# A change to a kernel

A Trainium2 kernel in raw Bass. Each change is traced through the code before it is run; then its result is given, and at the end why.

## The inputs

From the reference program:

~~~python
D_MODEL = 1024
BATCH = 1
SEQ = 256
DEPTH = 2
DEC_BATCH = 1
DEC_SEQ = 64
PAST_LEN = 128
CHUNK = 64
Q_BLOCK = 128
HEAD_DIM = 64
MIX_WIDTH = D_MODEL
H_MEM = 4
MEM_WIDTH = H_MEM * HEAD_DIM
SELF_WIDTH = MIX_WIDTH - MEM_WIDTH
H_A = SELF_WIDTH // (2 * HEAD_DIM)
H_B = SELF_WIDTH // HEAD_DIM
N_MEM = 256
N_BUCKETS = 32
REL_MAX_DIST = 128
D_FF = ((8 * D_MODEL // 3 + 127) // 128) * 128
N_A = DEPTH // 2
N_B = DEPTH - N_A
EPS = 1e-6
NEG_INF = -1e30
SCALE = HEAD_DIM ** -0.5
kernel_name = 'yoco_diff_fox_streaming_step'
~~~

The reference program's inputs, by name, type and shape:

~~~text
x_prompt: float32 [1, 256, 1024]
x_sample: float32 [1, 64, 1024]
mem_prompt: float32 [1, 256, 1024]
cache_a_k: float32 [1, 1, 128, 6, 2, 64]
cache_a_v: float32 [1, 1, 128, 6, 128]
cache_b_k: float32 [1, 128, 12, 64]
cache_b_v: float32 [1, 128, 12, 64]
cache_b_logf: float32 [1, 128, 12]
cache_mem_k: float32 [2, 1, 256, 4, 64]
cache_mem_v: float32 [2, 1, 256, 4, 64]
rel_table: float32 [32, 6]
g_ffn1: float32 [2, 1024]
w_ffn1_in: float32 [2, 1024, 5632]
w_ffn1_out: float32 [2, 2816, 1024]
g_attn: float32 [2, 1024]
g_ffn2: float32 [2, 1024]
w_ffn2_in: float32 [2, 1024, 5632]
w_ffn2_out: float32 [2, 2816, 1024]
w_out: float32 [2, 1024, 1024]
g_mem: float32 [2, 1024]
w_mkv: float32 [2, 1024, 512]
g_qm: float32 [2, 64]
g_km: float32 [2, 64]
w_in_a: float32 [1, 1024, 2560]
g_qa: float32 [1, 64]
g_ka: float32 [1, 64]
lam_q1: float32 [1, 64]
lam_k1: float32 [1, 64]
lam_q2: float32 [1, 64]
lam_k2: float32 [1, 64]
g_sub: float32 [1, 128]
w_in_b: float32 [1, 1024, 1024]
g_qb: float32 [1, 64]
g_kv: float32 [1024]
w_kv: float32 [1024, 1548]
b_f: float32 [12]
g_kb: float32 [64]
~~~

## The kernel

This version passes the check below. Parts that the changes do not touch are left out, as marked.

~~~python
import math
from contextlib import ExitStack
import concourse.bass as bass
import numpy as np
from concourse import mybir
F32 = mybir.dt.float32
F32R = mybir.dt.float32r
ALU = mybir.AluOpType
ACT = mybir.ActivationFunctionType
AX = mybir.AxisListType
P = 128
D = 1024
KD = D // P
D_FF = 2816
KF = D_FF // P
ROWS_P, ROWS_S, PAST, N_MEM = 256, 64, 128, 256
R = ROWS_P + ROWS_S
HD = 64
H_A, H_B, H_MEM = 6, 12, 4
N_BUCKETS = 32
EPS = 1e-6
SCALE = HD ** -0.5
NEG = -1e30
LAM_INIT = 0.8 - 0.6 * math.exp(-0.3 * 0)
BLK = KD * 256
BLK_OUT = (KF // 2) * P
NREL = ROWS_P + P - 1
GAIN = {n: KD * i for i, n in enumerate(
    ["mem0", "mem1", "ffn1_0", "attn_0", "ffn2_0", "kv", "ffn1_1", "attn_1", "ffn2_1"])}
# ... lines 30 to 37 stand in the diff
PAIR0, TILE0, XN0 = {}, {}, {}
_n = _t = _x = 0
for _name, _pairs, _tiles, _xs in STAGES:
    PAIR0[_name], TILE0[_name], XN0[_name] = _n, _t, _x
    _n, _t, _x = _n + _pairs, _t + _tiles, _x + _xs
NEXT = {a[0]: b[0] for a, b in zip(STAGES, STAGES[1:])}
# ... lines 44 to 50 stand in the diff
AUX0["mkv1"] = AUX0["mkv0"] + 2 + 2
AUX0["pa_q"] = AUX0["mkv1"] + 2 + 2
# ... lines 53 to 61 left out
def offsets(sizes):
    at, table = 0, {}
    for name, n in sizes:
        table[name] = (at, n)
        at += n
    return table, at
EARLY_AT, EARLY = offsets([("gain", NGAIN), ("ones_d", 1), ("eps", 1), ("ident", P)])
SELECT_AT, SELECT = offsets([("selq", 14 + P), ("selo", 15 + P), ("spread", 8 * P)])
LATE_AT, LATE = offsets([("causal", 256), ("zero", 1), ("bf", H_B), ("clf", H_B)])
# ... lines 71 to 98 left out
def encoder_kernel(nc, a):
    ctx = ExitStack()
    with ctx:
        def sb(name, shape, dt=F32, where=ctx):
            return where.enter_context(nc.sbuf_tensor(name, shape, dt))
        def sem(name):
            return ctx.enter_context(nc.semaphore(name))
        raw = [sb(f"raw{s}", [P, BLK]) for s in range(2)]
# ... lines 107 to 112 left out
        xhi = sb("xhi", [P, KD, R], F32R)
# ... lines 114 to 123 left out
        qk = sb("qk", [P, 14, R])
        vT = sb("vT", [P, 6, R])
# ... lines 126 to 131 stand in the diff
            turns = sb("turns", [P, DEC + DEC_HI], F32R, region)
# ... lines 133 to 144 stand in the diff
            hid = sb("hid", [P, 2, R], F32, region)
            lz = sb("lz", [P, 3, H_B], F32, region)
# ... lines 147 to 152 left out
        idd = sb("idd", [P, HD])
        sb("pad", [P, 1344])
# ... lines 155 to 166 stand in the diff
        ssum = sb("ssum", [P, R])
        r = sb("r", [P, R])
# ... lines 169 to 172 left out
        gsub = sb("gsub", [P, 1])
        lam = sb("lam", [P, 4])
# ... lines 175 to 178 left out
        lf8 = sb("lf8", [P, 4, H_B])
# ... lines 180 to 182 left out
        scratch = nc.dram_tensor("bias_scratch", [64, H_A, NREL + 1], F32, kind="Internal").ap()
        banks = [ctx.enter_context(nc.psum_tensor(f"bank{i}", [P, 512], F32)) for i in range(6)]
# ... lines 185 to 190 left out
        ident, gain, ones_d, epsc = (part(early, EARLY_AT, n) for n in ("ident", "gain", "ones_d", "eps"))
        selq, selo, spread = (part(select, SELECT_AT, n) for n in ("selq", "selo", "spread"))
        causal, zero, bfb, clf = (part(late, LATE_AT, n) for n in ("causal", "zero", "bf", "clf"))
# ... lines 194 to 197 left out
        landed = [sem(f"landed{s}") for s in range(2)]
        hi_ready = [sem(f"hi_ready{s}") for s in range(2)]
        lo_ready = [sem(f"lo_ready{s}") for s in range(2)]
        half_used = sem("half_used")
        acc_ready = sem("acc_ready")
        acc_free = sem("acc_free")
# ... lines 204 to 250 left out
        lam_sum = sem("lam_sum")
        lam_exp = sem("lam_exp")
# ... lines 253 to 264 stand in the diff
        d_scratch = sem("d_scratch")
        d_bias = sem("d_bias")
# ... lines 267 to 269 left out
        CONST = 16 * len(const_loads)
        weights = {"mkv0": a["w_mkv"][0:2], "mkv1": a["w_mkv"][2:4], "pa": a["w_in_a"], "pb": a["w_in_b"],
# ... lines 272 to 278 left out
        def _(sp):
            def load_pair(stage, i, n):
                size = block_size(stage)
                for s in range(2):
                    if not isinstance(n, int) or n >= 1:
                        sp.wait_ge(lo_ready[s], n)
                    sp.dma_start(raw[s][:, 0:size].unsqueeze(1),
                                 weights[stage][bass.ds(2 * i + s, 1)].rearrange("o p m -> p o m")
                                 ).then_inc(landed[s], 16)
            def load_stage(stage, first=0, end=None):
                end = end or dict((q[0], q[1]) for q in STAGES)[stage]
                if end - first > 1:
                    with sp.Fori(first, end) as i:
                        load_pair(stage, i, PAIR0[stage] + i)
                else:
                    load_pair(stage, first, PAIR0[stage] + first)
            stores = [0]
# ... lines 296 to 320 stand in the diff
            store(a["o_akT"].rearrange("(k p) r -> p k r", p=P), qk[:, 6:12])
            store(a["o_avT"].rearrange("(k p) r -> p k r", p=P), vT[:])
            load_stage("in1")
            sp.wait_ge(av_done, NU)
            sp.dma_start(ckT[:], a["cbkT"].rearrange("(k p) r -> p k r", p=P)).then_inc(d_cache_b, 16)
            sp.dma_start(cv[:], a["cbv"]).then_inc(d_cache_b, 16)
            sp.dma_start(cmk[:], a["cmkT"][1].rearrange("(k p) r -> p k r", p=P)).then_inc(d_cache_b, 16)
            sp.dma_start(cmv[:], a["cmv"][1].rearrange("(k p) r -> p k r", p=P)).then_inc(d_cache_b, 16)
# ... lines 329 to 352 left out
        def _(pe):
# ... lines 354 to 388 left out
            def head_broadcast(hn, f0, w, tiles=None):
                idx, s_n, _ = HNORM[hn]
                pe.wait_ge(hr_ready, idx + 1)
                for j in range(s_n) if tiles is None else tiles:
                    wait_aux(f0 + j)
                    mm(aux[(f0 + j) % 2][:, 0:w], pair_of(j)[0:64], rs[:, 0:w], start=True, stop=True
                       ).then_inc(aux_ready, 1)
            def turn_values(f0, src, tiles, chunks):
                f = f0
                for lo, n in chunks:
                    for v0 in range(0, tiles, 4):
                        wait_aux(f)
                        for v in range(v0, min(v0 + 4, tiles)):
                            last = nc.tensor.transpose(aux[f % 2][0:n, (v - v0) * P:(v - v0 + 1) * P],
                                                       src[:, v, lo:lo + n], ident[:])
                        last.then_inc(aux_ready, 1)
                        f += 1
                return f
            def projection(stage, w, groups, tiles, xin=(xhi, xlo), norm_at=0, after=None):
# ... lines 408 to 421 stand in the diff
                            ).then_inc(acc_ready, 1)
                    if j == norm_at and stage in NORM:
# ... lines 424 to 429 left out
            def ffn_in(stage, stats=None, tail=None):
                n0, t0, x0 = PAIR0[stage], TILE0[stage], XN0[stage]
# ... lines 432 to 443 stand in the diff
                                ).then_inc(acc_ready, 1)
                        if first and j == 0 and stage in NORM:
# ... lines 446 to 449 left out
                if tail:
                    body(1, False)
                    body(2, False, tail)
                    with pe.Fori(0, 4) as i:
                        body(2 * i + 3, False)
                        body(2 * i + 4, False)
                else:
# ... lines 457 to 463 stand in the diff
                    for q in range(2):
                        for slot in range(2):
                            pe.wait_ge(lo_ready[slot], n0 + 2 * i + q + 1)
                            if slot == 0:
                                wait_acc(t0 + 2 * i + q, 2)
# ... lines 469 to 472 left out
                            last = product(banks[q][:, 0:R], slot, 0, P,
                                           range(slot * (KF // 2), KF), KF // 2,
# ... lines 475 to 483 stand in the diff
                    if i >= len(units):
# ... lines 485 to 488 left out
                    for n, (c, b, at, _, keys) in enumerate(unit["segs"]):
                        first = n == 0 or unit["segs"][n - 1][1] != b
# ... lines 491 to 592 left out
            def mix_out(stage, layer):
# ... lines 594 to 601 left out
                for j in range(8):
                    pair, slot, col = j // 4, (j // 2) % 2, j % 2
# ... lines 604 to 609 left out
                    for n, k in enumerate(range(KD)):
# ... lines 611 to 615 left out
                        mm(acc, wh, mixlo[:, k, :], start=False, stop=False)
                        last = mm(acc, wl, mixhi[:, k, :], start=False, stop=n == 7)
# ... lines 618 to 644 stand in the diff
            projection("pa", R, [("pa_q", 0, 2), ("pa_k", 6, 3)], 20, after=after_pa)
            pe.wait_ge(acc_free, TILE0["pa"] + 20)
            turn_values(AUX0["pa_v"], vT, 6, V_CHUNKS)
            head_broadcast("pa_k", AUX0["pa_k"], R)
            pe.wait_ge(aux_free, AUX0["kv"])
            pe.wait_ge(d_cache_a, 64)
# ... lines 651 to 664 left out
            def tail_kv(j):
                f = AUX0["kv"] + 1 + 6
                if j == 0:
                    pe.wait_ge(acc_free, TILE0["kv"] + 12)
                    turn_values(AUX0["kv"] + 1, vT, 6, V_CHUNKS)
                if j != 1:
                    return
                wait_aux(f)
                for c, lo in enumerate((0, 128, 192)):
                    last = nc.tensor.transpose(aux[f % 2][:, 16 * c:16 * c + H_B], zT[:, lo:lo + P],
                                               ident[0:H_B, 0:H_B])
                last.then_inc(aux_ready, 1)
                head_broadcast("kv", f + 1, R)
# ... lines 678 to 713 left out
        def _(act):
# ... lines 715 to 718 left out
            def split_hi(slot, n, size, used_sem, used):
                act.wait_ge(landed[slot], 16 * n + 16)
                if used_sem is not None:
                    act.wait_ge(used_sem, used)
                nc.scalar.activation(whi[slot][:, 0:size], raw[slot][:, 0:size], ACT.Copy
                                     ).then_inc(hi_ready[slot], 1)
# ... lines 725 to 739 left out
            def head_root(hn, w, **tmp):
                idx, s_n, s0 = HNORM[hn]
                if hn == "sub":
                    act.wait_ge(sub_stat, s_n)
                else:
                    nc.scalar.preload_act_table_set("natural_log_exp_and_others")
                    act.wait_ge(hstat, s0 + s_n)
                inverse_root(HS[0:64, 0:w], 64, w, hr_ready, idx + 1, **tmp)
# ... lines 748 to 752 left out
            def input_hi(src, dst, gname, k):
                nc.scalar.activation(dst, src, ACT.Identity,
                                     scale=gain[:, GAIN[gname] + k:GAIN[gname] + k + 1]).then_inc(xn_hi, 1)
            def stream_square(g, k, src, w):
                if g or k >= 2:
                    act.wait_ge(ssum_step, KD * g + k - 1)
                nc.scalar.activation(sq[:, k % 2, 0:w], src, ACT.Square).then_inc(sq_ready, 1)
            def projection(stage, w, groups, tiles, dst, roots_at, late_split=False, early_split=False,
# ... lines 761 to 767 left out
                for j in range(tiles):
                    pair, slot, col = j // 4, (j // 2) % 2, j % 2
                    if col == 1 and not (late_split and j == tiles - 1) and not (early_split and j == 1):
                        size = BLK if pair < tiles // 4 - 1 else nxt
                        split_hi(slot, n0 + pair + 1, size, acc_ready, t0 + j + 1)
                    for hn, first in groups:
                        if 0 <= j - first < HNORM[hn][1]:
                            act.wait_ge(acc_free, t0 + j + 1)
                            head_square(hn, j - first, dst(j), w)
                    if j in roots_at:
# ... lines 778 to 794 stand in the diff
                            split_hi(1, n0 + i + 1, BLK if size is None else size, acc_ready, t0 + 4 * i + 4)
                        act.wait_ge(hid_ready, m0 + 2 * i + c + 1)
# ... lines 797 to 815 stand in the diff
                        d = 2 * i + q
# ... lines 817 to 819 left out
                        if xn:
                            act.wait_ge(ssum_step, KD * NORM[xn] + d - 1)
                            act.wait_ge(acc_free, t0 + d + 1)
# ... lines 823 to 826 left out
                            nc.scalar.activation(sq[:, q, :], x[:, bass.ds(d, 1), :].rearrange("p o r -> p (o r)"),
# ... lines 828 to 835 stand in the diff
                for j in range(8):
                    pair, slot, col = j // 4, (j // 2) % 2, j % 2
                    act.wait_ge(acc_free, t0 + j + 1)
# ... lines 839 to 896 left out
                out_hi(len(units) - 1)
# ... lines 898 to 929 stand in the diff
            mix_out("wo0", 0, "ffn2_0", "in1")
# ... lines 931 to 934 left out
            act.wait_ge(acc_ready, TILE0["kv"])
            nc.scalar.activation(wf_hi[:], wf[:], ACT.Copy).then_inc(wf_hi_ready, 1)
            projection("kv", R, [("kv", 0)], 12, lambda j: kbT[:, j, :], {7: "kv"})
            act.wait_ge(aux_ready, AUX0["kv"] + 1)
            for k in range(KD):
                input_hi(x[:, k, :], xhi[:, k, :], "ffn1_1", k)
            def tail_kv():
                act.wait_ge(lf_step, 1)
                nc.scalar.preload_act_table_set("natural_log_exp_and_others")
                nc.scalar.activation(lt[:, 1], lt[:, 0], ACT.Exp, scale=-1.0).then_inc(lf_act, 1)
                act.wait_ge(lf_step, 2)
# ... lines 946 to 952 stand in the diff
                    return
# ... lines 954 to 959 left out
            projection("pb", R, [("pb_q", 0), ("pb_m", 6)], 8, lambda j: qk[:, j, :], {6: "pb_q"}, True,
                       after=decays_hi)
# ... lines 962 to 967 left out
        def _(dve):
            tt, stt, ts = nc.vector.tensor_tensor, nc.vector.scalar_tensor_tensor, nc.vector.tensor_scalar
            chain = [0]
            def link(ins):
                ins.then_inc(dve_chain, 1)
                chain[0] += 1
                dve.wait_ge(dve_chain, chain[0])
            def f32(t):
                return t.bitcast(F32)
            def split_lo(slot, n, size):
                dve.wait_ge(hi_ready[slot], n + 1)
                tt(wlo[slot][:, 0:size], raw[slot][:, 0:size], f32(whi[slot][:, 0:size]), ALU.subtract
                   ).then_inc(lo_ready[slot], 1)
# ... lines 981 to 992 left out
            def head_root(hn, w, tmp=(rt0, rt1, rt2)):
                idx = HNORM[hn][0]
                if idx:
                    dve.wait_ge(aux_ready, HEAD_READ[hn])
                v, t0_ = newton(HS[0:64, 0:w], 64, w, tmp)
                val = tmp[1]
                link(tt(val[0:64, 0:w], v, t0_, ALU.mult))
                link(nc.vector.tensor_copy(rs[:, 0:w], val[0:64, 0:w]))
                tt(rs[32:64, 0:w], val[32:64, 0:w], f32(rs[32:64, 0:w]), ALU.subtract).then_inc(hr_ready, 1)
            def head_scale(hn, f0, dst, g, w, tiles=None):
                for j in range(HNORM[hn][1]) if tiles is None else tiles:
                    dve.wait_ge(aux_ready, f0 + j + 1)
                    stt(out=dst(j), in0=dst(j), scalar=g(j), in1=aux[(f0 + j) % 2][:, 0:w],
                        op0=ALU.mult, op1=ALU.mult).then_inc(aux_free, 1)
# ... lines 1007 to 1013 left out
            def take_values(f0, tiles, chunks, dst):
                f = f0
                for c, (_, n) in enumerate(chunks):
                    for v0 in range(0, tiles, 4):
                        m = min(4, tiles - v0) * P
                        dve.wait_ge(aux_ready, f + 1)
                        nc.vector.tensor_copy(dst(c)[0:n, v0 * P:v0 * P + m], aux[f % 2][0:n, 0:m]
                                              ).then_inc(aux_free, 1)
                        f += 1
                return f
# ... lines 1024 to 1026 left out
            def inputs_lo(stage, gname, src, w, lo=xlo, hi=xhi, tiles=range(KD)):
                for k in tiles:
                    dve.wait_ge(xn_hi, XN0[stage] + k + 1)
                    input_lo(src(k), GAIN[gname] + k, k, w, lo, hi)
            def projection(stage, w, normed, tiles, dst, vdst, roots_at, late_split=False, after=None,
                           early_split=False):
                n0, t0 = PAIR0[stage], TILE0[stage]
# ... lines 1034 to 1038 left out
                for j in range(tiles):
                    pair, slot, col = j // 4, (j // 2) % 2, j % 2
                    dve.wait_ge(acc_ready, t0 + j + 1)
                    tt(dst(j) if j < normed else vdst(j - normed), banks[(t0 + j) % 4][:, 0:w], r[:, 0:w],
                       ALU.mult).then_inc(acc_free, 1)
                    if col == 1 and not (late_split and j == tiles - 1) and not (early_split and j == 1):
                        split_lo(slot, n0 + pair + 1, BLK if pair < tiles // 4 - 1 else nxt)
                    if j in roots_at:
# ... lines 1047 to 1062 stand in the diff
                        dve.wait_ge(acc_free, t0 + 4 * i + c + 3)
                        dve.wait_ge(silu_out, m0 + 2 * i + c + 1)
                        tt(hid[:, c, :], up[:, c, :], silu[:, c, :], ALU.mult).then_inc(hid_ready, 1)
                        if c == 1:
                            split_lo(1, n0 + i + 1, size)
# ... lines 1068 to 1085 stand in the diff
                        d = 2 * i + q
                        nsz = BLK_OUT if (size is None or q == 0) else size
                        if nsz:
                            split_lo(0, n0 + d + 1, nsz)
                        dve.wait_ge(acc_ready, t0 + d + 1)
                        xd = x[:, bass.ds(d, 1), :]
                        stt(out=xd, in0=banks[q][:, 0:R].unsqueeze(1), scalar=0.5, in1=xd,
                            op0=ALU.mult, op1=ALU.add).then_inc(acc_free, 1)
                        if xn:
                            dve.wait_ge(xn_hi, XN0[xn] + d + 1)
                            stt(out=xlo[:, bass.ds(d, 1), :], in0=xd, scalar=gain[:, bass.ds(GAIN[gname] + d, 1)],
                                in1=f32(xhi[:, bass.ds(d, 1), :]), op0=ALU.mult, op1=ALU.subtract
# ... lines 1098 to 1105 stand in the diff
                for j in range(8):
                    pair, slot, col = j // 4, (j // 2) % 2, j % 2
                    dve.wait_ge(acc_ready, t0 + j + 1)
                    tt(x[:, j, :], banks[(t0 + j) % 4][:, 0:R], x[:, j, :], ALU.add).then_inc(acc_free, 1)
                    dve.wait_ge(xn_hi, XN0[xn] + j + 1)
# ... lines 1111 to 1113 left out
            def attention(layer, after_first):
# ... lines 1115 to 1198 left out
                for i in range(len(units)):
# ... lines 1200 to 1206 left out
                    out_tile(i)
                    if layer == 0 and i == 7:
# ... lines 1209 to 1255 stand in the diff
                    if 6 <= t < 12:
                        head_scale(hn, AUX0[hn], lambda j: qk[:, first + j, :], lambda j: hgain("ka"), R, [j])
# ... lines 1258 to 1277 left out
            def tail_kv():
# ... lines 1279 to 1304 left out
                link(nc.vector.memset(lf8[0:64, 2, :], 0.0))
# ... lines 1306 to 1312 stand in the diff
                    return
# ... lines 1314 to 1334 left out
        def _(pool):
            def add_squares(g, w):
                for k in range(KD):
                    s = KD * g + k
                    pool.wait_ge(sq_ready, s + 1)
                    if k == 0:
                        if g >= 1:
                            pool.wait_ge(ms_ready, g)
                        nc.gpsimd.tensor_copy(ssum[:, 0:w], sq[:, 0, 0:w]).then_inc(ssum_step, 1)
                    else:
                        pool.wait_ge(ssum_step, s)
                        nc.gpsimd.tensor_tensor(ssum[:, 0:w], ssum[:, 0:w], sq[:, k % 2, 0:w], ALU.add
                                                ).then_inc(ssum_step, 1)
# ... lines 1348 to 1365 left out
            def attention(layer):
                units, u0 = UNITS[layer], NU * layer
                def normalise(i):
# ... lines 1369 to 1373 left out
                    for bank in range(0 if unit["kind"] == "diff" else 1, 2):
                        own = [n for n, seg in enumerate(unit["segs"]) if seg[1] == bank]
                        pool.wait_ge(rc_ready, 2 * u + bank + 1 if u < 6 else u + 7)
                        if unit["kind"] == "diff":
                            n0, n1 = own[0], own[-1] + 1
                            last = nc.gpsimd.tensor_tensor(
# ... lines 1380 to 1400 left out
                def sub_tiles_lo(tiles):
                    for t in tiles:
                        pool.wait_ge(sub_hi, t + 1)
                        nc.gpsimd.tensor_tensor(mixlo[:, t, :], out_tile_of(t), mixhi[:, t, :].bitcast(F32),
                                                ALU.subtract).then_inc(sub_lo, 1)
# ... lines 1406 to 1409 left out
                        out_lo(i - 1)
# ... lines 1411 to 1426 stand in the diff
                pool.dma_start(bias8[64 * half:64 * half + 64], shifted).then_inc(d_bias, 16)
            add_squares(2, R)
            pool.wait_ge(acc_ready, TILE0["pa"])
# ... lines 1430 to 1432 left out
            pool.wait_ge(acc_ready, TILE0["pa"] + 20)
# ... lines 1434 to 1467 left out
    col = np.arange(256)
# ... lines 1469 to 1481 left out
    hot = np.zeros((N_BUCKETS, NREL + 1), f)
    rel = np.arange(NREL) - 255
    hot[_t5_bucket(rel), np.arange(NREL)] = 1.0
# ... lines 1485 to 1516 left out
    o["gain"] = np.concatenate([c.reshape(KD, P).T for c in cols] + [np.tile(h, 2)[:, None] for h in heads]
                               + [a["g_sub"][0][:, None]], axis=1)
# ... lines 1519 to 1529 left out
    for name, table in (("early", EARLY_AT), ("select", SELECT_AT), ("late", LATE_AT)):
# ... lines 1531 to 1555 left out
~~~

## The check

Each version is built for the chip and then run in the instruction-level simulator with its race detector on. The run must end, and the outputs must be finite and agree with the reference within bounds. A version can fail by a data race, a semaphore race, a deadlock, NaN or inf, wrong values, a read of memory that it has not written, or a refusal by the build. The simulator fills memory that was never written with NaN and refuses most reads of bytes that still belong to an earlier tile.

## Change 1, to the kernel above

~~~diff
--- before.py
+++ after.py
@@ -30,8 +30,7 @@
 HGAIN = {n: 9 * KD + i for i, n in enumerate(
     ["qa", "ka", "qm0", "qm1", "km0", "km1", "qb", "kb", "sub"])}
 NGAIN = 9 * KD + 9
-STAGES = [("mkv0", 1, 4, KD), ("mkv1", 1, 4, KD),
-          ("in0", 11, 44, KD), ("out0", 8, 8, 0), ("pa", 5, 20, KD), ("wo0", 2, 8, 0),
+STAGES = [("in0", 11, 44, KD), ("mkv0", 1, 4, KD), ("mkv1", 1, 4, KD), ("out0", 8, 8, 0), ("pa", 5, 20, KD), ("wo0", 2, 8, 0),
           ("in1", 11, 44, KD), ("out1", 8, 8, 0), ("kv", 3, 12, KD),
           ("in2", 11, 44, KD), ("out2", 8, 8, 0), ("pb", 2, 8, KD), ("wo1", 2, 8, 0),
           ("in3", 11, 44, KD), ("out3", 8, 8, 0)]
@@ -44,7 +43,7 @@
 KIND = {"mkv": BLK, "in": BLK, "out": BLK_OUT, "pa": BLK, "pb": BLK, "wo": BLK, "kv": BLK}
 def block_size(stage):
     return KIND[stage.rstrip("0123456789")]
-NORM = {"mkv0": 0, "in0": 1, "pa": 2, "in1": 3, "kv": 4, "pb": 5, "in3": 6}
+NORM = {"in0": 0, "mkv0": 1, "pa": 2, "in1": 3, "kv": 4, "pb": 5, "in3": 6}
 HNORM = {"mkv0": (0, 2, 0), "mkv1": (1, 2, 2), "pa_q": (2, 6, 4), "pa_k": (3, 8, 10), "sub": (4, 6, None),
          "kv": (5, 6, 18), "pb_q": (6, 6, 24), "pb_m": (7, 2, 30)}
 AUX0 = {"mkv0": 0}
@@ -126,6 +125,7 @@
         mixhi = sb("mixhi", [P, KD, R], F32R)
         mixlo = sb("mixlo", [P, KD, R], F32R)
         with ExitStack() as region:
+            sb("beneath", [P, 8 * R], F32, region)
             memt = sb("memt", [P, KD, N_MEM], F32, region)
         with ExitStack() as region:
             sb("under", [P, 4 * 640], F32, region)
@@ -133,12 +133,6 @@
         qz = sb("qz", [P, 8, 5, P])
         rt0, rt1, rt2 = sb("rt0", [P, R]), sb("rt1", [P, R]), sb("rt2", [P, R])
         with ExitStack() as region:
-            with ExitStack() as start:
-                hot = sb("hot", [N_BUCKETS, NREL + 1], F32, start)
-                table = sb("table", [N_BUCKETS, H_A], F32, start)
-                trel = sb("trel", [H_A, NREL + 1], F32, start)
-                lamv = sb("lamv", [P, 4, HD], F32, start)
-                lamt = sb("lamt", [P, 2, HD], F32, start)
             gate = sb("gate", [P, 2, R], F32, region)
             silu = sb("silu", [P, 2, R], F32, region)
             up = sb("up", [P, 2, R], F32, region)
@@ -155,12 +149,23 @@
         hsq_hi = sb("hsq_hi", [P, 2, R], F32R)
         hsq_lo = sb("hsq_lo", [P, 2, R], F32R)
         with ExitStack() as region:
+            memhi = sb("memhi", [P, KD, N_MEM], F32R, region)
+            memlo = sb("memlo", [P, KD, N_MEM], F32R, region)
+        with ExitStack() as region:
             bias8 = sb("bias8", [P, H_A, 256], F32, region)
         kbT = sb("kbT", [P, 6, R])
         vrow = sb("vrow", [P, 3, 768])
+        with ExitStack() as region:
+            vmT = sb("vmT", [P, 4, N_MEM], F32, region)
         ckT = sb("ckT", [P, 6, PAST])
         cv = sb("cv", [P, 768])
         kmT = sb("kmT", [P, 2, 2, N_MEM])
+        with ExitStack() as region:
+            hot = sb("hot", [N_BUCKETS, NREL + 1], F32, region)
+            table = sb("table", [N_BUCKETS, H_A], F32, region)
+            trel = sb("trel", [H_A, NREL + 1], F32, region)
+            lamv = sb("lamv", [P, 4, HD], F32, region)
+            lamt = sb("lamt", [P, 2, HD], F32, region)
         vm = sb("vm", [P, 2, 2, N_MEM])
         cmk = sb("cmk", [P, 2, N_MEM])
         cmv = sb("cmv", [P, 2, N_MEM])
@@ -253,12 +258,12 @@
         trel_ready = sem("trel_ready")
         bias_in = sem("bias_in")
         dve_chain = sem("dve_chain")
-        d_mem = [sem(f"d_mem{q}") for q in range(4)]
+        d_mem = sem("d_mem")
         d_piece = [sem(f"d_piece{q}") for q in range(3)]
         piece_hi = sem("piece_hi")
         piece_lo = sem("piece_lo")
         d_early = sem("d_early")
-        d_x = sem("d_x")
+        d_x = [sem(f"d_x{q}") for q in range(4)]
         d_const = sem("d_const")
         d_cache_a = sem("d_cache_a")
         d_cache_b = sem("d_cache_b")
@@ -296,25 +301,28 @@
             def store(dst, src):
                 sp.dma_start(dst, src).then_inc(d_out, 16)
                 stores[0] += 1
-            mem_v = a["memT"].rearrange("(k p) r -> p k r", p=P)
+            x_v = a["xT"].rearrange("(k p) r -> p k r", p=P)
             for q in range(4):
-                sp.dma_start(raw[0][:, 512 * q:512 * (q + 1)], a["w_mkv"][0][:, 512 * q:512 * (q + 1)]
+                sp.dma_start(x[:, 2 * q:2 * q + 2], x_v[:, 2 * q:2 * q + 2]).then_inc(d_x[q], 16)
+                sp.dma_start(raw[0][:, 512 * q:512 * (q + 1)], weights["in0"][0][:, 512 * q:512 * (q + 1)]
                              ).then_inc(d_piece[q] if q < 3 else landed[0], 16)
-                sp.dma_start(memt[:, 2 * q:2 * q + 2], mem_v[:, 2 * q:2 * q + 2]).then_inc(d_mem[q], 16)
-            sp.dma_start(raw[1][:], a["w_mkv"][1]).then_inc(landed[1], 16)
+            sp.dma_start(raw[1][:], weights["in0"][1]).then_inc(landed[1], 16)
+            load_stage("in0", 1, 2)
+            sp.dma_start(memt[:], a["memT"].rearrange("(k p) r -> p k r", p=P)).then_inc(d_mem, 16)
+            load_stage("in0", 2)
+            load_stage("mkv0")
             load_stage("mkv1")
-            sp.dma_start(x[:], a["xT"].rearrange("(k p) r -> p k r", p=P)).then_inc(d_x, 16)
-            load_stage("in0")
-            sp.dma_start(ckT[:], a["cakT"].rearrange("(k p) r -> p k r", p=P)).then_inc(d_cache_a, 16)
-            sp.dma_start(cv[:], a["cav"]).then_inc(d_cache_a, 16)
-            sp.dma_start(cmk[:], a["cmkT"][0].rearrange("(k p) r -> p k r", p=P)).then_inc(d_cache_a, 16)
-            sp.dma_start(cmv[:], a["cmv"][0].rearrange("(k p) r -> p k r", p=P)).then_inc(d_cache_a, 16)
+            load_stage("out0", 0, 7)
             for layer in range(2):
                 st = f"mkv{layer}"
                 sp.wait_ge(aux_free, AUX0[st] + 4)
                 store(a["o_mkT"][layer].rearrange("(k p) r -> p k r", p=P), kmT[:, layer])
                 store(a["o_mv"][layer].rearrange("(k p) r -> p k r", p=P), vm[:, layer])
-            load_stage("out0")
+            sp.dma_start(ckT[:], a["cakT"].rearrange("(k p) r -> p k r", p=P)).then_inc(d_cache_a, 16)
+            sp.dma_start(cv[:], a["cav"]).then_inc(d_cache_a, 16)
+            sp.dma_start(cmk[:], a["cmkT"][0].rearrange("(k p) r -> p k r", p=P)).then_inc(d_cache_a, 16)
+            sp.dma_start(cmv[:], a["cmv"][0].rearrange("(k p) r -> p k r", p=P)).then_inc(d_cache_a, 16)
+            load_stage("out0", 7)
             load_stage("pa")
             load_stage("wo0")
             sp.wait_ge(aux_free, AUX0["kv"])
@@ -408,14 +416,12 @@
                 n0, t0, x0 = PAIR0[stage], TILE0[stage], XN0[stage]
                 for j in range(tiles):
                     pair, slot, col = j // 4, (j // 2) % 2, j % 2
-                    if col == 0 and not (j == 0 and stage == "mkv0"):
+                    if col == 0:
                         pe.wait_ge(lo_ready[slot], n0 + pair + 1)
                     wait_acc(t0 + j)
                     each = None
                     if j == 0:
                         def each(k):
-                            if stage == "mkv0" and k % 2 == 0:
-                                pe.wait_ge(piece_lo, k // 2 + 1) if k < 6 else pe.wait_ge(lo_ready[0], 1)
                             pe.wait_ge(xn_lo, x0 + k + 1)
                     product(banks[(t0 + j) % 4][:, 0:w], slot, col, 256, range(KD), KD,
                             lambda k: xin[0][:, k, 0:w], lambda k: xin[1][:, k, 0:w], True, True, each
@@ -432,12 +438,14 @@
                 def body(i, first, after=None):
                     for j in range(4):
                         slot, col = j // 2, j % 2
-                        if col == 0:
+                        if col == 0 and not (first and j == 0 and stage == "in0"):
                             pe.wait_ge(lo_ready[slot], n0 + i + 1)
                         wait_acc(t0 + 4 * i + j)
                         each = None
                         if first and j == 0:
                             def each(k):
+                                if stage == "in0" and k % 2 == 0:
+                                    pe.wait_ge(piece_lo, k // 2 + 1) if k < 6 else pe.wait_ge(lo_ready[0], 1)
                                 pe.wait_ge(xn_lo, x0 + k + 1)
                         product(banks[j][:, 0:R], slot, col, 256, range(KD), KD,
                                 lambda k: xhi[:, k, :], lambda k: xlo[:, k, :], True, True, each
@@ -457,7 +465,7 @@
                     with pe.Fori(0, 5) as i:
                         body(2 * i + 1, False)
                         body(2 * i + 2, False)
-            def ffn_out(stage):
+            def ffn_out(stage, after=None):
                 n0, t0 = PAIR0[stage], TILE0[stage]
                 h0 = {"out0": 0, "out1": KF, "out2": 2 * KF, "out3": 3 * KF}[stage]
                 def body(i, first):
@@ -475,9 +483,15 @@
                                            lambda k: hhi[:, k, :], lambda k: hlo[:, k, :],
                                            slot == 0, slot == 1, each)
                             last.then_inc(acc_ready if slot else half_used, 1)
+                        if after:
+                            after(2 * i + q)
                 body(0, True)
-                with pe.Fori(1, 4) as i:
-                    body(i, False)
+                if after:
+                    for i in range(1, 4):
+                        body(i, False)
+                else:
+                    with pe.Fori(1, 4) as i:
+                        body(i, False)
             def attention(layer, after_first=None):
                 units, u0 = UNITS[layer], NU * layer
                 def scores(i):
@@ -618,27 +632,32 @@
                     last.then_inc(acc_ready, 1)
             V_CHUNKS = [(0, P), (P, P), (256, 64)]
             pe.wait_ge(d_early, 16)
-            projection("mkv0", N_MEM, [], 4, norm_at=3)
-            pe.wait_ge(d_const, CONST)
-            mm(banks[4][0:H_A, 0:NREL + 1], table[:], hot[:], start=True, stop=True).then_inc(trel_ready, 1)
+            def biases(j):
+                if j == 3:
+                    pe.wait_ge(d_const, CONST)
+                    mm(banks[4][0:H_A, 0:NREL + 1], table[:], hot[:], start=True, stop=True).then_inc(trel_ready, 1)
             def stats_mkv0(j):
                 if j == 1:
                     head_stat("mkv0", 0, N_MEM)
                     head_stat("mkv0", 1, N_MEM)
-            def left_mkv(j):
-                if j == 1:
-                    tail_mkv(0, "mkv0")
-                if j == 3:
+            def left_mkv(d):
+                if d > 3:
+                    return
+                layer = d // 2
+                st = f"mkv{layer}"
+                if d == 0:
                     head_stat("mkv1", 0, N_MEM)
                     head_stat("mkv1", 1, N_MEM)
-            def tail_mkv(layer, st):
-                pe.wait_ge(bias_in, 1)
-                pe.wait_ge(acc_free, TILE0[st] + 4)
-                f = turn_values(AUX0[st], vT[:, 2 * layer:2 * layer + 2], 2, [(0, P), (P, P)])
-                head_broadcast(st, f, N_MEM)
-            projection("mkv1", N_MEM, [], 4, xin=(mixhi, mixlo), after=stats_mkv0)
-            ffn_in("in0", left_mkv, lambda j: tail_mkv(1, "mkv1") if j == 0 else None)
-            ffn_out("out0")
+                if d % 2 == 0:
+                    pe.wait_ge(acc_free, TILE0[st] + 4)
+                    turn_values(AUX0[st], vmT[:, 2 * layer:2 * layer + 2], 2, [(0, P), (P, P)])
+                else:
+                    head_broadcast(st, AUX0[st] + 2, N_MEM)
+            ffn_in("in0", biases)
+            pe.wait_ge(bias_in, 1)
+            projection("mkv0", N_MEM, [], 4, xin=(memhi, memlo))
+            projection("mkv1", N_MEM, [], 4, after=stats_mkv0)
+            ffn_out("out0", left_mkv)
             def after_pa(j):
                 if 10 <= j < 16:
                     head_broadcast("pa_q", AUX0["pa_q"], R, [j - 10])
@@ -778,17 +797,19 @@
                         head_root(roots_at[j], w)
                     if after:
                         after(j)
-            def ffn_in(stage, after_first=None, tail=None):
+            def ffn_in(stage, after=None):
                 n0, t0 = PAIR0[stage], TILE0[stage]
                 m0 = {"in0": 0, "in1": KF, "in2": 2 * KF, "in3": 3 * KF}[stage]
                 if stage in NORM:
                     row_norm(stage, R)
+                if stage == "in0":
+                    split_hi(0, n0 + 1, BLK, acc_ready, t0 + 2)
                 nc.scalar.preload_act_table_set("silu_and_others")
                 def body(i, size):
                     for c in range(2):
                         act.wait_ge(acc_free, t0 + 4 * i + c + 1)
                         nc.scalar.activation(silu[:, c, :], gate[:, c, :], ACT.Silu).then_inc(silu_out, 1)
-                        if c == 0:
+                        if c == 0 and not (stage == "in0" and isinstance(i, int) and i == 0):
                             split_hi(0, n0 + i + 1, BLK if size is None else size, acc_ready, t0 + 4 * i + 2)
                     for c in range(2):
                         if c == 1:
@@ -797,19 +818,14 @@
                         settle()
                         nc.scalar.activation(hhi[:, bass.ds(2 * i + c, 1), :], hid[:, c:c + 1, :], ACT.Copy
                                              ).then_inc(hh_ready, 1)
-                if after_first:
-                    body(0, None)
-                    after_first()
-                    nc.scalar.preload_act_table_set("silu_and_others")
-                    body(1, None)
-                    tail()
-                    with act.Fori(2, 10) as i:
+                if after:
+                    for i in range(3):
                         body(i, None)
-                else:
-                    with act.Fori(0, 10) as i:
-                        body(i, None)
+                        after(i)
+                with act.Fori(3 if after else 0, 10) as i:
+                    body(i, None)
                 body(10, block_size(NEXT[stage]))
-            def ffn_out(stage, gname, xn):
+            def ffn_out(stage, gname, xn, after=None):
                 n0, t0 = PAIR0[stage], TILE0[stage]
                 def body(i, size):
                     for q in range(2):
@@ -828,8 +844,13 @@
                                                  ACT.Square).then_inc(sq_ready, 1)
                         if nsz:
                             split_hi(1, n0 + d + 1, nsz, acc_ready, t0 + d + 1)
-                with act.Fori(0, 3) as i:
-                    body(i, None)
+                if after:
+                    for i in range(3):
+                        body(i, None)
+                        after(2 * i + 1)
+                else:
+                    with act.Fori(0, 3) as i:
+                        body(i, None)
                 body(3, block_size(NEXT[stage]) if stage in NEXT else 0)
             def mix_out(stage, layer, gname, xn):
                 n0, t0 = PAIR0[stage], TILE0[stage]
@@ -898,32 +919,34 @@
             hu0 = {"out0": 0, "out1": 8, "out2": 16, "out3": 24}
             act.dma_start(early[:], a["early"]).then_inc(d_early, 16)
             act.wait_ge(d_early, 16)
+            nc.scalar.preload_act_table_set("natural_log_exp_and_others")
             for q in range(4):
+                act.wait_ge(d_x[q], 16)
+                for k in (2 * q, 2 * q + 1):
+                    input_hi(x[:, k, :], xhi[:, k, :], "ffn1_0", k)
                 act.wait_ge(d_piece[q] if q < 3 else landed[0], 16)
                 nc.scalar.activation(whi[0][:, 512 * q:512 * (q + 1)], raw[0][:, 512 * q:512 * (q + 1)], ACT.Copy
                                      ).then_inc(piece_hi if q < 3 else hi_ready[0], 1)
-                act.wait_ge(d_mem[q], 16)
                 for k in (2 * q, 2 * q + 1):
-                    input_hi(memt[:, k, :], xhi[:, k, 0:N_MEM], "mem0", k)
-            for k in range(4):
-                stream_square(0, k, memt[:, k, :], N_MEM)
+                    stream_square(NORM["in0"], k, x[:, k, :], R)
             split_hi(1, 0, BLK, None, 0)
-            for k in range(4, KD):
-                stream_square(0, k, memt[:, k, :], N_MEM)
+            def memory_in(i):
+                if i == 0:
+                    act.wait_ge(d_mem, 16)
+                    for k in range(KD):
+                        input_hi(memt[:, k, :], memhi[:, k, :], "mem0", k)
+                else:
+                    for k in range(4 * i - 4, 4 * i):
+                        stream_square(NORM["mkv0"], k, memt[:, k, :], N_MEM)
+            ffn_in("in0", memory_in)
+            act.wait_ge(acc_ready, TILE0["mkv0"])
             for k in range(KD):
-                input_hi(memt[:, k, :], mixhi[:, k, 0:N_MEM], "mem1", k)
+                input_hi(memt[:, k, :], xhi[:, k, 0:N_MEM], "mem1", k)
             projection("mkv0", N_MEM, [("mkv0", 0)], 4, lambda j: kmT[:, 0, j, :], {}, early_split=True)
-            act.wait_ge(d_x, 16)
-            act.wait_ge(acc_ready, TILE0["mkv0"] + 4)
-            for k in range(KD):
-                input_hi(x[:, k, :], xhi[:, k, :], "ffn1_0", k)
             act.wait_ge(lam_sum, 1)
             nc.scalar.activation(lam[:, 2:4], lam[:, 0:2], ACT.Exp).then_inc(lam_exp, 1)
-            for k in range(KD):
-                stream_square(NORM["in0"], k, x[:, k, :], R)
             projection("mkv1", N_MEM, [("mkv1", 0)], 4, lambda j: kmT[:, 1, j, :], {1: "mkv0"})
-            ffn_in("in0", lambda: head_root("mkv1", N_MEM), lambda: None)
-            ffn_out("out0", "attn_0", "pa")
+            ffn_out("out0", "attn_0", "pa", lambda d: head_root("mkv1", N_MEM) if d == 1 else None)
             projection("pa", R, [("pa_q", 0), ("pa_k", 6)], 20, lambda j: qk[:, j, :], {7: "pa_q", 16: "pa_k"}, True)
             split_hi(1, PAIR0["wo0"], BLK, acc_ready, TILE0["wo0"])
             attention(0, lambda: None)
@@ -946,7 +969,7 @@
                 nc.scalar.activation(lt[:, 3], lt[:, 2], ACT.Ln).then_inc(lf_act, 1)
                 nc.scalar.preload_act_table_set("silu_and_others")
                 act.wait_ge(d_out, STORED["in2"])
-            ffn_in("in2", lambda: None, tail_kv)
+            ffn_in("in2", lambda i: tail_kv() if i == 1 else None)
             ffn_out("out2", "attn_1", "pb")
             def decays_hi(j):
                 if j != 4:
@@ -1047,16 +1070,19 @@
                         head_root(roots_at[j], w)
                     if after:
                         after(j)
-            def ffn_in(stage, after_first=None, tail=None):
+            def ffn_in(stage, after=None):
                 n0, t0 = PAIR0[stage], TILE0[stage]
                 m0 = {"in0": 0, "in1": KF, "in2": 2 * KF, "in3": 3 * KF}[stage]
                 if stage in NORM:
                     row_norm(stage, R)
+                if stage == "in0":
+                    split_lo(0, n0 + 1, BLK)
                 def body(i, size):
                     for c in range(2):
                         dve.wait_ge(acc_ready, t0 + 4 * i + c + 1)
                         tt(gate[:, c, :], banks[c][:, 0:R], r[:], ALU.mult).then_inc(acc_free, 1)
-                    split_lo(0, n0 + i + 1, size)
+                    if not (stage == "in0" and isinstance(i, int) and i == 0):
+                        split_lo(0, n0 + i + 1, size)
                     for c in range(2):
                         dve.wait_ge(acc_ready, t0 + 4 * i + c + 3)
                         tt(up[:, c, :], banks[2 + c][:, 0:R], r[:], ALU.mult).then_inc(acc_free, 1)
@@ -1068,18 +1094,14 @@
                         dve.wait_ge(hh_ready, m0 + 2 * i + c + 1)
                         tt(hlo[:, bass.ds(2 * i + c, 1), :], hid[:, c:c + 1, :],
                            f32(hhi[:, bass.ds(2 * i + c, 1), :]), ALU.subtract).then_inc(hl_ready, 1)
-                if after_first:
-                    body(0, BLK)
-                    after_first()
-                    body(1, BLK)
-                    tail()
-                    with dve.Fori(2, 10) as i:
+                if after:
+                    for i in range(3):
                         body(i, BLK)
-                else:
-                    with dve.Fori(0, 10) as i:
-                        body(i, BLK)
+                        after(i)
+                with dve.Fori(3 if after else 0, 10) as i:
+                    body(i, BLK)
                 body(10, block_size(NEXT[stage]))
-            def ffn_out(stage, gname, xn):
+            def ffn_out(stage, gname, xn, after=None):
                 n0, t0 = PAIR0[stage], TILE0[stage]
                 def body(i, size):
                     for q in range(2):
@@ -1098,8 +1120,14 @@
                                 ).then_inc(xn_lo, 1)
                         if nsz:
                             split_lo(1, n0 + d + 1, nsz)
-                with dve.Fori(0, 3) as i:
-                    body(i, None)
+                        if after:
+                            after(d)
+                if after:
+                    for i in range(3):
+                        body(i, None)
+                else:
+                    with dve.Fori(0, 3) as i:
+                        body(i, None)
                 body(3, block_size(NEXT[stage]) if stage in NEXT else 0)
             def mix_out(stage, layer, gname, xn):
                 n0, t0 = PAIR0[stage], TILE0[stage]
@@ -1209,47 +1237,58 @@
                         sub_scale(range(3))
                     if layer == 0 and i == 8:
                         sub_scale(range(3, 6))
-            nc.vector.memset(vrow[64:128, 2, :], 0.0)
             nc.vector.memset(f32(lf8_hi[:]), 0.0)
             nc.vector.memset(f32(lf8_lo[:]), 0.0)
             for q in range(4):
+                inputs_lo("in0", "ffn1_0", lambda k: x[:, k, :], R, tiles=(2 * q, 2 * q + 1))
                 if q < 3:
                     dve.wait_ge(piece_hi, q + 1)
                 else:
                     dve.wait_ge(hi_ready[0], 1)
                 tt(wlo[0][:, 512 * q:512 * (q + 1)], raw[0][:, 512 * q:512 * (q + 1)],
                    f32(whi[0][:, 512 * q:512 * (q + 1)]), ALU.subtract).then_inc(piece_lo if q < 3 else lo_ready[0], 1)
-                inputs_lo("mkv0", "mem0", lambda k: memt[:, k, :], N_MEM, tiles=(2 * q, 2 * q + 1))
             split_lo(1, 0, BLK)
-            inputs_lo("mkv1", "mem1", lambda k: memt[:, k, :], N_MEM, mixlo, mixhi)
             def hgain(name):
                 return gain[:, HGAIN[name]:HGAIN[name] + 1]
-            projection("mkv0", N_MEM, 2, 4, lambda j: kmT[:, 0, j, :], lambda v: vT[:, v, 0:N_MEM], {},
-                       early_split=True)
-            dve.wait_ge(d_const, CONST)
-            tt(lamt[:, 0, :], lamv[:, 0, :], lamv[:, 1, :], ALU.mult)
-            link(tt(lamt[:, 1, :], lamv[:, 2, :], lamv[:, 3, :], ALU.mult))
-            nc.vector.tensor_reduce(lam[:, 0:2], lamt[:], AX.X, ALU.add).then_inc(lam_sum, 1)
-            dve.wait_ge(trel_ready, 1)
-            ts(trel[:], banks[4][0:H_A, 0:NREL + 1], 1.0 / SCALE, None, ALU.mult).then_inc(bias_in, 1)
-            inputs_lo("in0", "ffn1_0", lambda k: x[:, k, :], R)
-            dve.wait_ge(lam_exp, 1)
-            link(tt(lam[:, 0:1], lam[:, 3:4], lam[:, 2:3], ALU.subtract))
-            link(nc.vector.memset(lam[0:64, 1:2], 1.0))
-            link(ts(lam[64:128, 1:2], lam[64:128, 0:1], LAM_INIT, None, ALU.subtract))
-            link(ts(gsub[:], gain[:, HGAIN["sub"]:HGAIN["sub"] + 1], 1.0 - LAM_INIT, None, ALU.mult))
-            ts(lf8[:, 3, :], clf[:], 1.0 / SCALE, None, ALU.mult)
-            projection("mkv1", N_MEM, 2, 4, lambda j: kmT[:, 1, j, :], lambda v: vT[:, 2 + v, 0:N_MEM], {1: "mkv0"})
-            def tail_mkv(layer, st):
-                take_values(AUX0[st], 2, [(0, P), (P, P)], lambda c: vm[:, layer, c, :])
-                head_scale(st, AUX0[st] + 2, lambda j: kmT[:, layer, j, :], lambda j: hgain(f"km{layer}"), N_MEM)
-            def tail_mkv1():
-                tail_mkv(1, "mkv1")
-                dve.wait_ge(d_bias, 32)
-            tail_mkv(0, "mkv0")
-            dve.wait_ge(d_scratch, 16)
-            ffn_in("in0", lambda: head_root("mkv1", N_MEM), tail_mkv1)
-            ffn_out("out0", "attn_0", "pa")
+            def memory_in(i):
+                if i == 0:
+                    inputs_lo("mkv0", "mem0", lambda k: memt[:, k, :], N_MEM, memlo, memhi)
+                if i == 1:
+                    dve.wait_ge(trel_ready, 1)
+                    ts(trel[:], banks[4][0:H_A, 0:NREL + 1], 1.0 / SCALE, None, ALU.mult).then_inc(bias_in, 1)
+                if i == 2:
+                    dve.wait_ge(d_const, CONST)
+                    tt(lamt[:, 0, :], lamv[:, 0, :], lamv[:, 1, :], ALU.mult)
+                    link(tt(lamt[:, 1, :], lamv[:, 2, :], lamv[:, 3, :], ALU.mult))
+                    nc.vector.tensor_reduce(lam[:, 0:2], lamt[:], AX.X, ALU.add).then_inc(lam_sum, 1)
+            ffn_in("in0", memory_in)
+            inputs_lo("mkv1", "mem1", lambda k: memt[:, k, :], N_MEM)
+            projection("mkv0", N_MEM, 2, 4, lambda j: kmT[:, 0, j, :], lambda v: vmT[:, v, :], {}, early_split=True)
+            projection("mkv1", N_MEM, 2, 4, lambda j: kmT[:, 1, j, :], lambda v: vmT[:, 2 + v, :], {1: "mkv0"})
+            def left_mkv(d):
+                if d > 3:
+                    return
+                layer = d // 2
+                st = f"mkv{layer}"
+                if d == 0:
+                    dve.wait_ge(d_scratch, 128)
+                if d % 2 == 0:
+                    take_values(AUX0[st], 2, [(0, P), (P, P)], lambda c: vm[:, layer, c, :])
+                else:
+                    head_scale(st, AUX0[st] + 2, lambda j: kmT[:, layer, j, :], lambda j: hgain(f"km{layer}"), N_MEM)
+                if d == 1:
+                    head_root("mkv1", N_MEM)
+                if d == 2:
+                    nc.vector.memset(vrow[64:128, 2, :], 0.0)
+                    dve.wait_ge(lam_exp, 1)
+                    link(tt(lam[:, 0:1], lam[:, 3:4], lam[:, 2:3], ALU.subtract))
+                    link(nc.vector.memset(lam[0:64, 1:2], 1.0))
+                    link(ts(lam[64:128, 1:2], lam[64:128, 0:1], LAM_INIT, None, ALU.subtract))
+                    link(ts(gsub[:], gain[:, HGAIN["sub"]:HGAIN["sub"] + 1], 1.0 - LAM_INIT, None, ALU.mult))
+                    ts(lf8[:, 3, :], clf[:], 1.0 / SCALE, None, ALU.mult)
+                if d == 3:
+                    dve.wait_ge(d_bias, 32)
+            ffn_out("out0", "attn_0", "pa", left_mkv)
             def norm_pa(hn, first, tiles):
                 for j in tiles:
                     t = first + j
@@ -1306,7 +1345,7 @@
                 link(nc.vector.tensor_copy(lf8_hi[:, 0:4 * H_B], lf8[:].rearrange("p c h -> p (c h)")))
                 tt(lf8_lo[:, 0:4 * H_B], lf8[:].rearrange("p c h -> p (c h)"), f32(lf8_hi[:, 0:4 * H_B]),
                    ALU.subtract).then_inc(lf_ready, 1)
-            ffn_in("in2", lambda: None, tail_kv)
+            ffn_in("in2", lambda i: tail_kv() if i == 1 else None)
             ffn_out("out2", "attn_1", "pb")
             def decays_lo(j):
                 if j != 5:
@@ -1411,16 +1450,18 @@
                 if layer == 0:
                     sub_tiles_lo(range(6))
                 out_lo(len(units) - 1)
+            add_squares(0, R)
             for dst, src in const_loads:
                 pool.dma_start(dst[:], src).then_inc(d_const, 16)
-            add_squares(0, N_MEM)
+            pool.wait_ge(bias_in, 1)
+            for p in range(0, 64, 8):
+                pool.dma_start(scratch[p:p + 8].rearrange("p h x -> h p x"),
+                               trel[:].unsqueeze(1).broadcast_to([H_A, 8, NREL + 1])).then_inc(d_scratch, 16)
+                pool.wait_ge(acc_ready, 16 + p // 2)
+            add_squares(1, N_MEM)
             head_squares_lo("mkv0", lambda j: kmT[:, 0, j, :], N_MEM, acc_free, lambda j: TILE0["mkv0"] + j + 1)
-            pool.wait_ge(bias_in, 1)
-            pool.dma_start(scratch.rearrange("p h x -> h p x"),
-                           trel[:].unsqueeze(1).broadcast_to([H_A, 64, NREL + 1])).then_inc(d_scratch, 16)
-            add_squares(1, R)
             head_squares_lo("mkv1", lambda j: kmT[:, 1, j, :], N_MEM, acc_free, lambda j: TILE0["mkv1"] + j + 1)
-            pool.wait_ge(d_scratch, 16)
+            pool.wait_ge(d_scratch, 128)
             row = H_A * (NREL + 1)
             shifted = bass.AP(scratch.tensor, 63, [[row - 1, 64], [NREL + 1, H_A], [1, 256]])
             for half in range(2):
~~~

### Trace

1. Hunks in order.
- STAGES/NORM: in0 moves ahead of mkv0 and mkv1. PAIR0 becomes in0 0, mkv0 11, mkv1 12, out0 13; TILE0 becomes 0, 44, 48, 52; XN0 becomes 0, 8, 16, 24. NORM in0=0, mkv0=1.
- SBUF: "beneath" goes under memt; hot, table, trel, lamv, lamt move to lie over vm, cmk, cmv; memhi/memlo lie over bias8, kbT, vrow; vmT lies over ckT, cv.
- Semaphores: d_mem single, d_x four.
- SP: x and the first in0 block come in pieces; memt loads between pairs 1 and 2; caches load later.
- PE: piece waits move to in0; ffn_out gains `after`; the trel matmul into banks[4] moves into in0; value and head tails move to out0.
- ACT: ffn_in gains `after` for i = 0, 1, 2, and the first split moves early; memory squares run inside in0.
- DVE: the same structure; trel, lam and left_mkv move.
- Pool: add_squares(0, R) first, then constants, eight scratch DMAs paced by acc_ready, then add_squares(1, N_MEM).

2. Layout. Are any bytes reused too early? hot (384 floats, 1536 B), table 24 B, trel 1536 B, lamv 1024 B and lamt 512 B make about 4.6 KB from the start of vm (4096 B), reaching into cmk (2048 B). The first vm write is `take_values` at d == 0, behind `dve.wait_ge(d_scratch, 128)`, which is all eight DMAs at 16 each. hot and table are read by PE before `trel_ready`, which DVE has waited on. cmk loads after `sp.wait_ge(aux_free, AUX0[st] + 4)` for layer 1, later than DVE's lam work. Every new region is overlaid by larger later tensors: 18432 B of beneath+memt sits under a 10240 B pad plus turns or under qz (20480 B), and memhi+memlo (16384 B) under bias8+kbT+vrow (6144+7680+9216 B). So the space does not obviously grow.

3. First in0 block. PE skips the lo_ready wait at j == 0 and instead uses `pe.wait_ge(piece_lo, k // 2 + 1) if k < 6 else pe.wait_ge(lo_ready[0], 1)`. Piece q holds columns 512q to 512q+511, which are k = 2q and 2q+1 at 256 each. The counts are 3 pieces plus lo_ready[0] = 1. j == 2 still waits lo_ready[1] >= 1. This closes.

4. Early split. ACT runs `split_hi(0, n0 + 1, BLK, acc_ready, t0 + 2)` before body 0, and body 0 skips its own. PE reaches tile 2 before any evacuation is needed, because four banks are free. DVE's `split_lo(0, n0 + 1, BLK)` mirrors it. Pair 1 in slot 0 is therefore split once. This closes.

5. trel. PE at j == 3 waits `d_const, CONST`. Does Pool issue these loads without needing PE's tile 3? Pool first runs add_squares(0, R), fed by ACT's eight squares; with g = 0, ACT waits at k = 7 for ssum_step 6, which Pool gives as it goes. Then it issues the loads. trel_ready follows, and DVE's `memory_in(1)` writes trel and gives bias_in = 1. How the callback is called in PE's ffn_in is on left-out lines; trel_ready is taken as given in the most favourable case.

6. Memory inputs. ACT's memory_in(0) waits d_mem, which SP issues after pair 1's load; pair 1 needs lo_ready 1, which is available. xn_hi rises from 8 to 16, and DVE's inputs_lo waits `XN0[stage] + k + 1` = 9 to 16. This closes.

7. Memory squares against Pool. ACT's ffn_in runs `for i in range(3): body(i, None); after(i)`. After body(1), memory_in(1) runs `for k in range(4 * i - 4, 4 * i)`, so k = 0 to 3, with g = NORM["mkv0"] = 1. stream_square has `if g or k >= 2: act.wait_ge(ssum_step, KD * g + k - 1)`. The waits are 7 for k = 0, 8 for k = 1, 9 for k = 2, 10 for k = 3. Group 0 leaves ssum_step at 8, so k = 0 and 1 pass. k = 2 needs 9, which only the first copy in add_squares(1, N_MEM) gives.

8. Where is Pool then? Its order is `pool.wait_ge(bias_in, 1)`, then for p = 0, 8, ..., 56 a scratch DMA and `pool.wait_ge(acc_ready, 16 + p // 2)`, and only then add_squares(1, N_MEM). The waits are 16, 20, 24, 28, 32, 36, 40, 44. Step 9 of ssum_step thus needs acc_ready = 44, which is all of in0's 44 tiles.

9. Can in0 reach 44, or even 16, with ACT held after body(1)? The weights of pair n need lo_ready n + 1. ACT splits pair i + 1 in body i: `split_hi(0, n0 + i + 1, ...)` for slot 0 and `split_hi(1, n0 + i + 1, ...)` for slot 1. After body(1), pairs 0 to 2 are split. PE's body for pair 3 waits `pe.wait_ge(lo_ready[slot], n0 + i + 1)` = 4, which needs hi_ready 4 from ACT's body(2). So PE completes at most tiles 0 to 11, and acc_ready stops at 12 at most.

10. Does another engine raise it? DVE in body(2) evacuates gate and up tiles but waits `silu_out, m0 + 2 * i + c + 1` = 5, which ACT gives only in body(2). Its split_lo waits hi_ready. SP's loads wait lo_ready. No printed line increments acc_ready apart from PE's tiles. The first Pool wait, acc_ready >= 16, is already above 12.

11. The cycle: ACT at ssum_step >= 9 waits for Pool; Pool at acc_ready >= 16 waits for PE; PE at lo_ready >= 4 waits for DVE's split, which waits for ACT's hi_ready. ACT's queue is strict FIFO by the Trainium skill, so body(2) cannot pass the held square. If bias_in came late, Pool would merely be held sooner; the cycle holds on every schedule.

12. Remaining places. left_mkv on PE, DVE and SP uses aux_free 0 to 8 in the order values 2, heads 2 per layer: mkv0 at 0 and mkv1 at 4. `load_stage("out0", 0, 7)` before the stores leaves pair 7 for after them, and the tails end at d == 3. PE waits bias_in before reusing banks[4]. None of these is reached.

13. Ranking: the stall after ACT's body(1) is certain and early, and nothing in steps 2 to 6 shows a fault before it. The forecast is a deadlock among ACT, Pool, PE and DVE during in0.

Verdict before the run: it deadlocks (chance of passing: 3 in 100).

### Result

The version deadlocked.

~~~text
DeadlockException: Deadlock detected!
simulate(): machine quiescent with 10 timeline(s) still parked — deadlock:
  Core 0: PE waits for DVE, DVE waits for ACT, ACT waits for PL, PL waits for PE.
  The program has branches, so an instruction said to be still to come may never run.
  Core 0: PE is stuck at I-9881 (FusedRegOps, just before kernel.py:369): lo_ready0 (Sem104) is 3 and must be >= 4. DVE I-7648 (TensorTensor, kernel.py:1002) would add 1, but DVE is stuck at it; 46 more instructions would add to it.
  Core 0: DVE is stuck at I-7648 (TensorTensor, kernel.py:1002): hi_ready0 (Sem102) is 3 and must be >= 4. ACT I-6219 (Activation, kernel.py:742) would add 1, but comes 4 instructions after I-6212, where ACT is stuck; 46 more instructions would add to it.
  Core 0: ACT is stuck at I-6212 (Activation, kernel.py:778): ssum_step (Sem112) is 8 and must be >= 9. PL I-9345 (TensorCopy, kernel.py:1382) would add 1, but comes 8 instructions after I-9329, where PL is stuck; 47 more instructions would add to it.
  Core 0: PL is stuck at I-9329 (DMACopy, kernel.py:1458): acc_ready (Sem107) is 12 and must be >= 16. PE I-617 (Matmul
~~~

## Trying a fix

Steps 7 to 11 name it: ACT needs ssum_step 9 (it is 8), while PL waits for acc_ready 16 (it is 12), ahead of add_squares(1, N_MEM). The group must precede the paced scratch loop; both its squares and the pacing then stay.

~~~diff
--- before.py
+++ after.py
@@ -1454,4 +1454,5 @@
             for dst, src in const_loads:
                 pool.dma_start(dst[:], src).then_inc(d_const, 16)
+            add_squares(1, N_MEM)
             pool.wait_ge(bias_in, 1)
             for p in range(0, 64, 8):
@@ -1459,5 +1460,4 @@
                                trel[:].unsqueeze(1).broadcast_to([H_A, 8, NREL + 1])).then_inc(d_scratch, 16)
                 pool.wait_ge(acc_ready, 16 + p // 2)
-            add_squares(1, N_MEM)
             head_squares_lo("mkv0", lambda j: kmT[:, 0, j, :], N_MEM, acc_free, lambda j: TILE0["mkv0"] + j + 1)
             head_squares_lo("mkv1", lambda j: kmT[:, 1, j, :], N_MEM, acc_free, lambda j: TILE0["mkv1"] + j + 1)
~~~

Pool now gives steps 9 to 16 as ACT's memory squares arrive after bodies 1 and 2; those bodies need nothing from the scratch loop. `ms_ready` 1 still protects `ssum`, and `bias_in` needs only the constants, issued earlier. The loop then finds acc_ready free to climb to 44. Counts and space stay unchanged. The remaining risk is a race or overlay in the memory tails of out0, which the deadlock hid and which rests partly on left-out lines. Chance of passing: 82 in 100.

The patched version passed the check.

The run confirms the cure: Pool takes the memory squares before any `acc_ready` wait; nothing was run on a chip. Given up is an overlap: the first scratch DMA now waits for `memory_in(2)`'s squares. "must precede" is too strong, since moving ACT's squares behind in0 would also break the cycle. "`bias_in` needs only the constants" is false: it also needs PE's `trel_ready` and DVE's `memory_in(1)`. No hunk was tested alone.

## Why change 1 failed

The deciding rule comes from the code's waits: a wait must not precede, on one queue, the increment that its own satisfaction depends on.

Before the change no `acc_ready` wait stood between Pool's two groups of squares: the scratch copy was one DMA behind `bias_in`, with no pacing.

A chip would hang too, as the Trainium skill lists unsatisfiable semaphore waits as a cause of hangs.

The trace in hindsight. Steps 7 to 11 decided it.

Step 1 is false in "to lie over vm, cmk, cmv": the tensors total 4632 B, vm is 4096 B and cmk 2048 B, so they end in cmk. Step 10 is false in "evacuates gate and up tiles": in `body(2)` `split_lo(0, n0 + i + 1, size)` comes before the up tiles, and DVE is stuck there, short of both up tiles and the silu_out wait.

Step 5 rested on left-out lines for PE's callback; acc_ready reaching 12 fits it. Step 2 is false in adding up `bias8+kbT+vrow`: the region of `bias8` closes before `kbT`, so `kbT` starts where `bias8` did, and `kbT` and `vrow` cover 7680 + 9216 = 16896 B, still above 16384 B. Step 12 is false in giving SP a `left_mkv`: SP only waits for `aux_free` before its stores. The failing run did not reach the tails of step 12; the patched version keeps them and the layout of step 2, and passed.

To carry over. When a paced loop of waits is put on a queue ahead of work that another engine's counter needs, compute how far the awaited counter can rise while that work is still undone, and compare it with every wait of the loop, up to the last.
